# A change to a kernel

A Trainium2 kernel in Tile. Each change is traced through the code before it is run; then its result is given, and at the end why.

## The inputs

From the reference program:

~~~python
D_MODEL = 1024
BATCH = 1
SEQ = 256
DEPTH = 2
D_FF = 2816
DSA_HEADS = 4
DSA_HEAD_DIM = 128
IDX_HEADS = 8
IDX_DIM = 64
TOPK_MAX = 256
RWKV_HEADS = 8
RWKV_HEAD_DIM = 64
RWKV_WIDTH = RWKV_HEADS * RWKV_HEAD_DIM
DECAY_LORA = 64
AAA_LORA = 64
GATE_LORA = 128
RWKV_GN_EPS = 64e-5
DIFF_HEADS = 4
DIFF_QK_DIM = 64
DIFF_V_DIM = 2 * DIFF_QK_DIM
N_BRANCH = 3
BRANCH_WIDTH = 512
Q_BLOCK = 128
NORM_EPS = 1e-6
A_QKV = DSA_HEADS * DSA_HEAD_DIM
A_IQ = IDX_HEADS * IDX_DIM
DSA_SEGMENTS = (A_QKV, A_QKV, A_QKV, A_IQ, IDX_DIM, IDX_HEADS)
RWKV_SEGMENTS = (RWKV_WIDTH, RWKV_WIDTH, RWKV_WIDTH, DECAY_LORA, AAA_LORA, GATE_LORA)
DIFF_SEGMENTS = (DIFF_HEADS * 2 * DIFF_QK_DIM, DIFF_HEADS * 2 * DIFF_QK_DIM, DIFF_HEADS * DIFF_V_DIM)
GATE_COLS = N_BRANCH * D_MODEL
GROUP_SEGMENTS = (sum(DSA_SEGMENTS), sum(RWKV_SEGMENTS), sum(DIFF_SEGMENTS), GATE_COLS)
D_IN = sum(GROUP_SEGMENTS)
RWKV_STREAM = sum(RWKV_SEGMENTS)
kernel_name = 'hybrid_dsa_rwkv7_diffattn_block'
~~~

The reference program's inputs, by name, type and shape:

~~~text
x: float32 [1, 256, 1024]
ffn1_norm_pre: float32 [2, 1024]
ffn1_norm_post: float32 [2, 1024]
ffn1_w_gate: float32 [2, 1024, 2816]
ffn1_w_up: float32 [2, 1024, 2816]
ffn1_w_down: float32 [2, 2816, 1024]
mix_norm_pre: float32 [2, 1024]
mix_norm_post: float32 [2, 1024]
w_in: float32 [2, 1024, 8520]
rwkv_mu: float32 [2, 1792]
rwkv_w0: float32 [2, 512]
rwkv_w_up: float32 [2, 64, 512]
rwkv_a0: float32 [2, 512]
rwkv_a_up: float32 [2, 64, 512]
rwkv_g_up: float32 [2, 128, 512]
rwkv_k_k: float32 [2, 512]
rwkv_k_a: float32 [2, 512]
rwkv_r_k: float32 [2, 512]
rwkv_ln_w: float32 [2, 512]
rwkv_ln_b: float32 [2, 512]
diff_lambda_q1: float32 [2, 64]
diff_lambda_k1: float32 [2, 64]
diff_lambda_q2: float32 [2, 64]
diff_lambda_k2: float32 [2, 64]
diff_subln: float32 [2, 128]
w_branch: float32 [2, 3, 512, 1024]
w_out: float32 [2, 1024, 1024]
ffn2_norm_pre: float32 [2, 1024]
ffn2_norm_post: float32 [2, 1024]
ffn2_w_gate: float32 [2, 1024, 2816]
ffn2_w_up: float32 [2, 1024, 2816]
ffn2_w_down: float32 [2, 2816, 1024]
~~~

## The kernel

This version passes the check below. Parts that the changes do not touch are left out, as marked.

~~~python
import math
from contextlib import ExitStack, contextmanager
import numpy as np
import concourse.bass as bass
from concourse import mybir
F32 = mybir.dt.float32
F32R = mybir.dt.float32r
I32 = mybir.dt.int32
AF = mybir.ActivationFunctionType
OP = mybir.AluOpType
AX = mybir.AxisListType
D = 1024
T = 256
DEPTH = 2
FF = 2816
EPS = 1e-6
RING = 4
EXTRA = 7
WARM = 13, 6
LAG = 2
PLACE = {"ffn1": 8, "mix": 48, "ffn2": 8}
GN_EPS = 64e-5
CDEC = math.exp(-0.5)
C_Q, C_K, C_V, C_QI, C_KI = 0, 512, 1024, 1536, 2048
C_RW = 2120
C_DQ, C_DK, C_DV = 3912, 4424, 4936
C_G = 5448
NEG = -1.0e30
LOW = -3.0e38
USED = -3.4e38
class Block:
    def __init__(self, tc, ins, out, ctx):
        self.tc, self.nc, self.ins, self.out = tc, tc.nc, ins, out
        self.cst = self.pool(ctx, "cst")
        self.xp = self.pool(ctx, "xp")
        self.x = [None, None]
        self.hp = self.pool(ctx, "hp")
        self.rawp = self.pool(ctx, "rawp", 2)
        self.pool(ctx, "line").tile([128, 16], F32, name="line")
        self.ring = self.pool(ctx, "ring", RING)
# ... lines 41 to 45 left out
        self.pool(ctx, "line2").tile([128, 8], F32, name="line")
        self.dr = self.pool(ctx, "dr", 2, space=bass.MemoryType.DRAM)
        self.acc = self.pool(ctx, "acc", 3, space=bass.MemoryType.PSUM)
# ... lines 49 to 56 left out
    def pool(self, ctx, name, bufs=1, **kw):
        if "space" not in kw:
            kw["reuse_waits"] = "tile"
        return ctx.enter_context(self.tc.tile_pool(name=name, bufs=bufs, **kw))
    def pn(self):
        return self.tc.high_priority(offset=6000000)
    def p0(self):
        return self.tc.high_priority(offset=4000000)
    def pe(self):
        return self.tc.high_priority(offset=3000000)
    def p1(self):
        return self.tc.high_priority(offset=2000000)
    @contextmanager
    def behind(self, *ins):
        with ExitStack() as c:
            for i in ins:
                if i is not None:
                    c.enter_context(self.tc.issue_after(i.ins))
            yield
    def bank(self, pool, name="ps"):
        return pool.tile([128, 512], F32, name=name, tag="b")
    def wide(self):
        self.turn += 1
        return self.bank((self.acc, self.rwp)[self.turn % 2])
    def constants(self):
        nc, c = self.nc, self.cst
        def t(shape, name, dt=F32):
            return c.tile(shape, dt, name=name)
        jz = self.gbp.tile([128, D], F32, name="jf", tag="gb")
# ... lines 86 to 90 left out
        def cmp(name, op):
            m = t([128, 128], name)
            nc.vector.tensor_scalar(m, jf, 0.0, None, op0=op)
            return m
# ... lines 95 to 105 left out
        def blk(d, m):
            nc.gpsimd.memset(m, 1.0)
            v = m.rearrange("p (b c) -> p b c", c=d)
            nb = 128 // d
            nc.gpsimd.affine_select(out=v, in_=v, compare_op=OP.is_ge, fill=0.0, base=0,
                                    pattern=[[-d, nb], [0, d]], channel_multiplier=1)
            nc.gpsimd.affine_select(out=v, in_=v, compare_op=OP.is_ge, fill=0.0, base=d - 1,
                                    pattern=[[d, nb], [0, d]], channel_multiplier=-1)
            return m
# ... lines 115 to 127 left out
        def causal(name, keep, fill):
            m = t([128, 256], name)
            nc.gpsimd.memset(m, keep)
            nc.gpsimd.affine_select(out=m[:, 128:256], in_=m[:, 128:256], compare_op=OP.is_ge, fill=fill, base=0,
                                    pattern=[[-1, 128]], channel_multiplier=1)
            return m
        self.cmS = causal("cmS", 0.0, LOW)
        t([128, 8], "line")
    def keep_warm(self, n):
        with self.pn(), self.behind(self.tr):
            ps = self.bank(self.acc)
            for _ in range(n):
                self.nc.tensor.matmul(ps, self.zero[:, :128], self.zero, start=True, stop=True)
    def tick(self):
        for job in list(self.jobs):
            with self.p1(), self.behind(self.last, self.small):
                if next(job, job) is job:
                    self.jobs.remove(job)
    def drain(self, *jobs):
        while any(j in self.jobs for j in jobs):
            self.tick()
    def start(self, job):
        self.jobs.append(job)
        return job
    def mm(self, *a, **k):
        self.small = self.nc.tensor.matmul(*a, **k)
    def tpose(self, *a, **k):
        self.small = self.nc.tensor.transpose(*a, **k)
    def load(self, src, k, n):
        raw = self.rawp.tile([128, 2048], F32, name="raw", tag="raw")
        r = raw[:, :k * n].rearrange("p (k n) -> p k n", n=n)
        with self.p0():
            cut = k if self.dma is not None else k // 2
            for a, b in ((0, cut), (cut, k)):
                if a < b:
                    self.dma = self.nc.sync.dma_start(r[:, a:b], src[a * 128:b * 128].rearrange("(k p) n -> p k n", p=128))
        if self.after_load is not None:
            f, self.after_load = self.after_load, None
            with self.behind(self.dma):
                f()
        return r
    def split(self, src, k, n, pool=None):
        pool = pool or self.ring
        hi = pool.tile([128, 1024], F32R, name="wh", tag="wh")[:, :k * n].rearrange("p (k n) -> p k n", n=n)
        lo = pool.tile([128, 1024], F32R, name="wl", tag="wl")[:, :k * n].rearrange("p (k n) -> p k n", n=n)
        with self.p0(), self.behind(*(self.first if self.last is None else ())):
            pair = self.split_to(hi, lo, src)
        if self.last is None:
            self.first = pair
        return hi, lo
    def split_to(self, hi, lo, src):
        return self.nc.scalar.copy(hi, src), self.nc.vector.tensor_sub(lo, src, hi.bitcast(F32))
    def mm3(self, ps, xh, xl, wh, wl, first, last, weights_stationary):
        mm = self.nc.tensor.matmul
        if weights_stationary:
            mm(ps, wh, xl, start=first, stop=False)
            mm(ps, wh, xh, start=False, stop=False)
            self.last = mm(ps, wl, xh, start=False, stop=last)
        else:
            mm(ps, xl, wh, start=first, stop=False)
            mm(ps, xh, wh, start=False, stop=False)
            self.last = mm(ps, xh, wl, start=False, stop=last)
    def run_skew(self, steps, head=0, tail=0):
        n = len(steps)
        order = [(t, i, None) for t in range(2) for i in range(head)]
        order += [(t, i, None) for i in range(head, n - tail) for t in range(2)]
        order += [(t, i, b) for t in range(2) for b in range(2) for i in range(n - tail, n)]
        held = {}
        for j, (t, i, b) in enumerate(order):
            if self.later and (head and j == head - 1 or tail and j == len(order) - 2):
                self.later.pop(0)()
            if i not in held:
                wait = RING <= i < head or i >= n - tail
                held[i] = steps[i][0](self.extra if wait else self.ring)
            steps[i][1](t, held[i], b)
            self.tick()
    def steps_b(self, rows, n, ksteps, xk, psum, done=None):
# ... lines 205 to 207 left out
        def mk(k0):
            def ld(pool):
                if k0 % (2 * per) == 0:
                    kk = min(2 * per, ksteps - k0)
                    raws[0] = self.load(rows(k0, kk), kk, n)
                o = k0 % (2 * per)
                return self.split(raws[0][:, o:o + per, :], per, n, pool)
            def go(t, w, only):
                if k0 == 0:
                    ps[t] = [psum() for _ in range(nb)]
                for kk in range(per):
                    xh, xl = xk(k0 + kk, t)
                    for b in range(nb) if only is None else (only,):
                        c0, c1 = b * 512, min(n, b * 512 + 512)
                        self.mm3(ps[t][b][:, :c1 - c0], xh, xl, w[0][:, kk, c0:c1], w[1][:, kk, c0:c1],
                                 k0 + kk == 0, k0 + kk == ksteps - 1, False)
                if k0 + per == ksteps and done is not None and only in (None, nb - 1):
                    done(t, ps[t])
            return ld, go
# ... lines 227 to 229 left out
    def load_a(self, w, c0, n):
        return self.load(w[:, c0:c0 + n], 8, n)
    def gemm_a(self, raw, n, ps):
        for j in range((n + 127) // 128):
            m = min(128, n - j * 128)
            wh, wl = self.split(raw[:, :, j * 128:j * 128 + m], 8, m)
            for k in range(8):
                self.mm3(ps[:m, j * 256:(j + 1) * 256], self.hh[:, k, :], self.hl[:, k, :],
                         wh[:, k, :], wl[:, k, :], k == 0, k == 7, True)
                if k % 8 == 7:
                    self.tick()
# ... lines 241 to 254 left out
    def bcast(self, row, n, pool, tag, name):
        g = pool.tile([128, n], F32, name=name, tag=tag)
        with self.p0(), self.behind(self.dma):
            self.nc.sync.dma_start(g, bass.AP(tensor=row.tensor, offset=row.offset, ap=[[0, 128], [1, n]]))
        return g
    def rstd(self, parts, width):
        nc = self.nc
        ss = self.st.tile([128, 2], F32, name="ss")
        s = 1.0 / math.sqrt(width)
        for i, p in enumerate(parts):
            j = self.sq.tile([128, 512], mybir.dt.bfloat16, name="junk")
            nc.scalar.activation(j, p, AF.Square, scale=s, accum_out=ss[:, i:i + 1])
        r = self.st.tile([128, 1], F32, name="rstd")
        nc.gpsimd.tensor_scalar(r, ss[:, 0:1], ss[:, 1:2], EPS, op0=OP.add, op1=OP.add)
        nc.gpsimd.tensor_tensor(r, r, self.mhalf[:, 0:1], op=OP.pow)
        return r
    def pre_norm(self, t):
        nc = self.nc
        if not self.phases:
            return
        if t == 0:
# ... lines 276 to 281 left out
        with self.pn():
            xs = [self.x[t][:, h * 512:(h + 1) * 512] for h in range(2)]
            r = self.rstd(xs, D)
            for h in range(2):
                xn = self.junk.tile([128, 512], F32, name="xn")
                nc.vector.scalar_tensor_tensor(xn, xs[h], r, g[:, h * 512:(h + 1) * 512], op0=OP.mult, op1=OP.mult)
                xns.append(xn)
        def rest():
            with self.pn(), self.behind(self.last):
                for h in range(2):
                    ps = self.bank(self.atp).rearrange("p (k c) -> p k c", c=128)
                    for k in range(4):
                        self.tr = nc.tensor.transpose(ps[:, k, :], xns[h][:, k * 128:(k + 1) * 128], self.ident)
                    sl = (slice(None), slice(h * 4, h * 4 + 4), slice(t * 128, t * 128 + 128))
                    pair = self.split_to(self.hh[sl], self.hl[sl], ps)
                if self.last is None:
                    self.first = pair
# ... lines 299 to 302 left out
    def new_h(self):
        o = PLACE[self.phases[0][0]]
        self.h = self.hp.tile([128, 16 * T + 40], F32R, name="h")[:, o - 8:o - 8 + 16 * T].rearrange(
            "p (k a c) -> p k a c", k=8, a=2)
        self.hl, self.hh = self.h[:, :, 0, :], self.h[:, :, 1, :]
    def hx(self, k, t):
        s = slice(t * 128, t * 128 + 128)
        return self.hh[:, k, s], self.hl[:, k, s]
    def post_norm(self, t, ps, g, factor):
        nc = self.nc
        with self.pn():
            r = self.rstd(ps, D)
            ys = []
            for h in range(2):
                y = self.junk.tile([128, 512], F32, name="xn")
                nc.vector.scalar_tensor_tensor(y, ps[h], factor, g[:, h * 512:h * 512 + 512], op0=OP.mult, op1=OP.mult)
                ys.append(y)
            for h, y in enumerate(ys):
                s = slice(h * 512, h * 512 + 512)
                nc.vector.scalar_tensor_tensor(self.x[t][:, s], y, r, self.x[t][:, s], op0=OP.mult, op1=OP.add)
                if not self.phases:
                    nc.sync.dma_start(self.out[0, t * 128:t * 128 + 128, s], self.x[t][:, s])
        self.pre_norm(t)
    def ffn(self, l, p, ctx):
# ... lines 327 to 331 left out
        gh = [gp.tile([128, 2, T], F32R, name=f"gh{i}") for i in range(11)]
        gl = [gp.tile([128, 2, T], F32R, name=f"gl{i}") for i in range(11)]
        gate = {}
        def gate_done(t, ps):
            gate[t] = ps[0]
        def up_done(t, ps):
            with self.p1():
                a = self.junk.tile([128, 512], F32, name="xn")
                nc.scalar.activation(a, gate[t], AF.Silu)
                nc.vector.tensor_mul(a, a, ps[0])
                tr = self.bank(self.atp).rearrange("p (k c) -> p k c", c=128)
                for k in range(4):
                    nc.tensor.transpose(tr[:, k, :], a[:, k * 128:(k + 1) * 128], self.ident)
                for q in range(2):
                    s = slice(t * 128, t * 128 + 128)
                    self.split_to(gh[q][:, :, s], gl[q][:, :, s], tr[:, 2 * q:2 * q + 2, :])
        def rows(w):
            return lambda k0, k: w[k0 * 128:(k0 + k) * 128, 0:512]
        acc = self.wide
        self.run_skew(self.steps_b(rows(wg), 512, 8, self.hx, acc, gate_done)
                      + self.steps_b(rows(wu), 512, 8, self.hx, acc, up_done), head=8 if self.last is not None else 4)
        for b in range(2, 11):
            rg = self.load_a(wg, b * 256, 256)
            ru = self.load_a(wu, b * 256, 256)
            a, u = self.junk.tile([128, 512], F32, name="xn"), up.tile([128, 512], F32, name="un")
# ... lines 357 to 364 left out
        def gx(k, t):
            s = slice(t * 128, t * 128 + 128)
            return gh[k // 2][:, k % 2, s], gl[k // 2][:, k % 2, s]
        self.run_skew(self.steps_b(lambda k0, k: wd[k0 * 128:(k0 + k) * 128, :], D, 22, gx, acc,
                                   lambda t, ps: self.post_norm(t, ps, gpost, 0.5)), tail=EXTRA)
    def params(self, l):
        nc, ins, prm = self.nc, self.ins, self.prm
        rows = self.ep.tile([128, 512], F32, name="prow", tag="s")[:34, :128]
        r = 0
        with self.p0(), self.behind(self.dma):
# ... lines 375 to 377 left out
            self.wau = prm.tile([128, 512], F32, name="wau")
            nc.sync.dma_start(self.wau[0:64, :], ins["rwkv_w_up"][l])
            nc.sync.dma_start(self.wau[64:128, :], ins["rwkv_a_up"][l])
            self.gup = prm.tile([128, 512], F32, name="gup")
# ... lines 382 to 386 left out
        lq = self.ep.tile([128, 512], F32, name="lq", tag="s")[:, :256].rearrange("p (a c) -> p a c", c=64)
# ... lines 388 to 391 left out
        with self.p1():
            ps = self.bank(self.atp)
            nc.tensor.transpose(ps[:, :34], rows, self.ident[:34, :34])
            col = prm.tile([128, 34], F32, name="col")
# ... lines 396 to 398 left out
            self.omu = prm.tile([128, 14], F32, name="omu")
            nc.vector.tensor_scalar(self.omu, self.mu, -1.0, 1.0, op0=OP.mult, op1=OP.add)
            self.oka = prm.tile([128, 4], F32, name="oka")
            nc.vector.tensor_scalar(self.oka, self.k_a, -1.0, 1.0, op0=OP.mult, op1=OP.add)
            self.rkb = prm.tile([128, 4, 2], F32, name="rkb")
            nc.vector.tensor_tensor(self.rkb, self.bones[:, None, :].to_broadcast([128, 4, 2]),
                                    self.r_k[:, :, None].to_broadcast([128, 4, 2]), op=OP.mult)
            pr = self.ep.tile([128, 512], F32, name="lpr", tag="s")[:, :128].rearrange("p (a c) -> p a c", c=64)
            lv = lq.rearrange("p (a b) c -> p a b c", b=2)
            nc.vector.tensor_tensor(pr, lv[:, :, 0, :], lv[:, :, 1, :], op=OP.mult)
            e = prm.tile([128, 2], F32, name="lam2")
            nc.vector.tensor_reduce(e, pr, axis=AX.X, op=OP.add)
            self.lam2 = e
    def mixer(self, l, ctx):
# ... lines 413 to 416 left out
        for t in range(2):
            d = self.dr.tile([128, D], F32, name=f"xd{t}")
            nc.sync.dma_start(d, self.x[t])
            xd.append(d)
        acc = lambda: self.bank(self.acc)
        va, vd = (self.xp.tile([128, 2, 512], F32, name=n, tag=tag) for n, tag in (("va", "x0"), ("vd", "x1")))
        def rows(c0):
            return lambda k0, k: w[k0 * 128:(k0 + k) * 128, c0:c0 + 512]
        def keep(dst):
            def f(t, ps):
                with self.pe():
                    nc.scalar.copy(dst[:, t, :], ps[0])
            return f
        wb = ins["w_branch"][l]
        gates, mx, kept = {}, {}, {}
        def gate(n, t, h):
            if n != 1 and (n, h) != (0, 0):
                return self.ep.tile([128, 512], F32, name="g", tag="s")
            key, o = (n, t if n == 1 else 0), h if n == 1 else t
            if not o:
                kept[key] = (self.tp.tile([128, 1024], F32, name="g1", tag="qk", bufs=4) if n == 1 else
                             self.xp.tile([128, 1024], F32, name="g0", tag="x0"))
            return kept[key][:, o * 512:o * 512 + 512]
        def gate_steps(n, h, acc=acc):
            def gate_done(t, ps):
                with self.pe():
                    gates[n, t, h] = gate(n, t, h)
                    nc.scalar.copy(gates[n, t, h], ps[0])
            return self.steps_b(rows(C_G + n * D + h * 512), 512, 8, self.hx, acc, gate_done)
        self.ep = self.pool(ctx, "ep", 10, side="right")
        with ExitStack() as c0:
            self.extra = self.pool(c0, "extra", 3)
            self.run_skew(self.steps_b(rows(C_V), 512, 8, self.hx, self.wide, keep(va))
                          + gate_steps(2, 0, self.wide), head=8)
        self.yp = self.pool(ctx, "yp")
        self.y2 = self.pool(ctx, "y2")
        c2 = ExitStack()
        c2.__enter__()
        self.tp = self.pool(c2, "tp", 2)
        c1 = ExitStack()
        c1.__enter__()
        self.rs = self.pool(c1, "rs", 2, side="right")
        self.lp = self.pool(c1, "lp", 12, side="right")
        self.arp = self.pool(c1, "arp", 4, side="right")
        self.params(l)
        def cols(c0, tag):
            d = self.tp.tile([128, 4, T], F32, name=tag, tag="qk", bufs=4)
            for b in range(2):
                raw = self.load_a(w, c0 + b * 256, 256)
                ps = acc()
                self.gemm_a(raw, 256, ps)
                with self.pe():
                    nc.scalar.copy(d[:, 2 * b:2 * b + 2, :], ps.rearrange("p (j c) -> p j c", c=T))
            return d
        self.gp = None
        st = {}
        st["qi"] = cols(C_QI, "qi")
        raw = self.load_a(w, C_KI, 72)
        ps = acc()
        self.gemm_a(raw, 72, ps)
        with self.pe():
            st["kw"] = self.tp.tile([128, 512], F32, name="kw", tag="rl", bufs=1)[:72, :T]
            nc.scalar.copy(st["kw"], ps[:72, :T])
        dsa = self.start(self.dsa(st, va))
        rwkv = self.rwkv_in(w, l, st)
        st["q"] = cols(C_Q, "q")
        st["k"] = cols(C_K, "k")
        self.run_skew(self.steps_b(rows(C_DV), 512, 8, self.hx, acc, keep(vd)))
        st["dq"] = cols(C_DQ, "dq")
        while "scored" not in st:
            self.tick()
        st["dk"] = cols(C_DK, "dk")
        diff = self.start(self.diff(st, vd))
        def pieces(y):
            return lambda k, t: tuple(p[k // 2][:, k % 2, t * 128:t * 128 + 128] for p in y)
        def proj_steps(n, y, prev=None, keep=False, last=False, acc=acc):
            def proj_done(h):
                def f(t, ps):
                    with self.p1():
                        g = gates[n, t, h]
                        nc.vector.tensor_mul(g, g, ps[0])
                        if prev is not None:
                            p = gates[prev, t, h]
                            nc.vector.tensor_add(p if keep else g, g, p)
                        if last:
                            tr = self.bank(self.atp).rearrange("p (k c) -> p k c", c=128)
                            for k in range(4):
                                nc.tensor.transpose(tr[:, k, :], g[:, k * 128:(k + 1) * 128], self.ident)
                            mx[t, h] = [self.ep.tile([128, 4, 128], F32R, name=n, tag="s") for n in ("mh", "ml")]
                            self.split_to(*mx[t, h], tr)
                return f
            out = []
            for h in range(2):
                src = lambda k0, k, h=h: wb[n, k0 * 128:(k0 + k) * 128, h * 512:h * 512 + 512]
                out += self.steps_b(src, 512, 4, pieces(y), acc, proj_done(h))
            return out
        def open_gates(*ns):
            for (n, _, _), g in gates.items():
                if n in ns:
                    nc.scalar.activation(g, g, AF.Sigmoid)
        for n, h in ((0, 0), (0, 1), (1, 0), (1, 1), (2, 1)):
            self.run_skew(gate_steps(n, h))
            if (n, h) == (1, 0):
                with self.p1():
                    open_gates(0)
        self.run_skew(proj_steps(0, st["ya"]))
        self.drain(rwkv)
        c1.__exit__(None, None, None)
        self.gp = self.pool(ctx, "gp", side="right")
        yb = self.new_y(self.gp)
        with self.p1():
            for i in range(2):
                self.split_to(yb[0][i], yb[1][i], st["yb"][:, 2 * i:2 * i + 2, :])
        with self.p1(), self.behind(self.exp):
            open_gates(1, 2)
        self.run_skew(proj_steps(1, yb, prev=0, keep=True))
        self.drain(dsa, diff)
        for t in range(2):
            self.x[t] = self.xp.tile([128, D], F32, name=f"xr{t}", tag=f"x{t}")
            nc.sync.dma_start(self.x[t], xd[t])
        gpost = self.bcast(ins["mix_norm_post"][l], D, self.gbp, "gb", "gpost")
        c2.__exit__(None, None, None)
        self.extra = self.pool(ctx, "extra", EXTRA)
        steps = proj_steps(2, st["yc"], prev=0, last=True, acc=self.wide)
        wo = ins["w_out"][l]
        steps += self.steps_b(lambda k0, k: wo[k0 * 128:(k0 + k) * 128, :], D, 8,
                              lambda k, t: tuple(p[:, k % 4, :] for p in mx[t, k // 4]), self.wide,
                              lambda t, ps: self.post_norm(t, ps, gpost, 1.0))
        self.run_skew(steps, tail=EXTRA)
    def new_y(self, pool):
        return [[pool.tile([128, 2, T], F32R, name=n, tag="y", bufs=8 if pool is self.gp else 4) for _ in range(2)]
                for n in ("yh", "yl")]
    def softmax(self, lm, n, S, name):
        nc = self.nc
        nm = self.st.tile([128, 4], F32, name="nm" + name)
        sm = self.st.tile([128, 4], F32, name="sm" + name)
        nc.vector.tensor_reduce(nm[:, :n], lm, axis=AX.X, op=OP.max, negate=True)
        for i in range(n):
            self.exp = nc.scalar.activation(lm[:, i, :], lm[:, i, :], AF.Exp, bias=nm[:, i:i + 1], accum_out=sm[:, i:i + 1])
        nc.vector.reciprocal(sm[:, :n], sm[:, :n])
        return sm
    def dsa(self, st, va):
        nc = self.nc
        qi, kw = st["qi"], st["kw"]
        ki = self.tp.tile([128, T], F32, name="ki", bufs=1)
        ps = self.bank(self.atp)
        self.mm(ps[:, :T], self.id2, kw[0:64, :], start=True, stop=True)
        nc.scalar.copy(ki, ps[:, :T])
        wi = self.tp.tile([128, 2, 8], F32, name="wi", bufs=1)
        ps = self.bank(self.atp)
        for t in range(2):
            self.tpose(ps[:, t * 8:t * 8 + 8], kw[64:72, t * 128:t * 128 + 128], self.ident[64:72, 64:72])
        nc.scalar.mul(wi, ps[:, :16].rearrange("p (t h) -> p t h", h=8), 8 ** -0.5)
        sel = []
        for t in range(2):
            S = 128 * (t + 1)
            o = 256 - S
            ts = slice(t * 128, t * 128 + 128)
            sc = self.tp.tile([128, S], F32, name="sc", tag="sc", bufs=2)
            for g in range(2):
                yield
                pss = [self.bank(self.atp)[:, :2 * S].rearrange("p (j s) -> p j s", s=S) for _ in range(2)]
                for j in range(2):
                    for b in range(2):
                        rw = slice(b * 64, b * 64 + 64)
                        self.mm(pss[b][:, j, :], qi[rw, 2 * g + j, ts], ki[rw, :S], start=True, stop=True)
                for b, ps in enumerate(pss):
                    rl = self.tp.tile([128, 512], F32, name="rl", tag="rl", bufs=1)[:, :2 * S].rearrange("p (j s) -> p j s", s=S)
                    nc.scalar.activation(rl, ps, AF.Relu, scale=0.125)
                    for j in range(2):
                        src = self.cmS[:, o:] if g == b == j == 0 else sc
                        head = 2 * (2 * g + j) + b
                        nc.vector.scalar_tensor_tensor(sc, rl[:, j, :], wi[:, t, head:head + 1], src,
                                                       op0=OP.mult, op1=OP.add)
            for _ in range(8):
                m8 = self.st.tile([128, 8], F32, name="m8")
                nc.vector.max(m8, sc)
                nc.vector.match_replace(sc, m8, sc, USED)
            nc.vector.tensor_scalar(sc, sc, USED, NEG, op0=OP.not_equal, op1=OP.mult)
            nc.vector.tensor_add(sc, sc, self.cmS[:, o:])
            sel.append(sc)
        st["scored"] = True
        while "k" not in st:
            yield
        q, k = st["q"], st["k"]
        pt0 = self.tp.tile([128, 4, T], F32, name="pt0", tag="pt0", bufs=1)
        pt1 = self.tp.tile([128, 4, 128], F32, name="pt1", tag="pt1", bufs=1)
        for t in range(2):
            S = 128 * (t + 1)
            ts = slice(t * 128, t * 128 + 128)
            lm = self.tp.tile([128, 1024], F32, name="lm", tag="lm", bufs=1)[:, :4 * S].rearrange("p (j s) -> p j s", s=S)
# ... lines 608 to 615 left out
            for h in range(4):
                nc.scalar.mul(lm[:, h, :], lm[:, h, :], rs[:, h:h + 1])
            for _ in range(LAG + t):
                yield
            for s in range(t + 1):
# ... lines 621 to 636 left out
    def diff(self, st, vd):
        nc = self.nc
        while "attended" not in st:
            yield
        q, k = st["dq"], st["dk"]
# ... lines 642 to 645 left out
        lam = self.prm.tile([128, 1], F32, name="lam")
        nc.vector.tensor_scalar(lam, e[:, 0:1], e[:, 1:2], self.li, op0=OP.subtract, op1=OP.add)
        for t in range(2):
            S = 128 * (t + 1)
            o = 256 - S
            ts = slice(t * 128, t * 128 + 128)
            pt0 = self.tp.tile([128, 4, 128], F32, name="dpt0", tag="pt0", bufs=1)
            pt1 = self.tp.tile([128, 4, 128], F32, name="dpt1", tag="pt1", bufs=1) if t else None
            for h2 in range(2):
                lm = self.tp.tile([128, 1024], F32, name="lm", tag="lm", bufs=1)[:, :4 * S].rearrange(
# ... lines 656 to 667 left out
                for j in range(2):
                    p0, p1 = lm[:, j, :], lm[:, 2 + j, :]
                    nc.vector.tensor_scalar(p1, p1, rs[:, 2 + j:3 + j], lam, op0=OP.mult, op1=OP.mult)
                    nc.vector.scalar_tensor_tensor(p0, p0, rs[:, j:j + 1], p1, op0=OP.mult, op1=OP.subtract)
                for _ in range(2 * LAG):
                    yield
                for s in range(t + 1):
# ... lines 675 to 686 left out
            ss = self.st.tile([128, 4], F32, name="dss")
            for h in range(4):
                j = self.sq.tile([128, 512], mybir.dt.bfloat16, name="junk")
# ... lines 690 to 692 left out
            yt = self.junk.tile([128, 512], F32, name="yt", tag="xn").rearrange("p (h c) -> p h c", c=128)
            for h in range(4):
                nc.vector.scalar_tensor_tensor(yt[:, h, :], ps[:, h, :], ss[:, h:h + 1], self.sub,
                                               op0=OP.mult, op1=OP.mult)
            yts.append(yt)
            yield
        for _ in range(2 * LAG):
            yield
        while self.gp is None:
            yield
        y = st["yc"] = self.new_y(self.gp)
        for t, yt in enumerate(yts):
            yield
            ps = self.bank(self.atp).rearrange("p (h c) -> p h c", c=128)
            for h in range(4):
                self.tpose(ps[:, h, :], yt[:, h, :], self.ident)
            for i in range(2):
                sl = (slice(None), slice(None), slice(t * 128, t * 128 + 128))
                self.split_to(y[0][i][sl], y[1][i][sl], ps[:, 2 * i:2 * i + 2, :])
    def rwkv_in(self, w, l, st):
        nc = self.nc
        def shifted(dst, m0):
            raw = self.load_a(w, C_RW + m0 * 128, 256)
            ps = self.bank(self.acc)
            self.gemm_a(raw, 256, ps)
            with self.pe():
                for j in range(2):
                    z, p = dst[j], ps[:, j * T:(j + 1) * T]
                    nc.scalar.mul(z, p, self.omu[:, m0 + j:m0 + j + 1])
                    nc.vector.scalar_tensor_tensor(z[:, 1:T], p[:, 0:T - 1], self.mu[:, m0 + j:m0 + j + 1], z[:, 1:T],
                                                   op0=OP.mult, op1=OP.add)
        wa = self.rs.tile([128, T], F32, name="wa", bufs=1)
        sg = self.rs.tile([128, T], F32, name="sg", bufs=1)
        shifted([wa, sg], 12)
        strip = self.rs.tile([128, 16, 16], F32, name="strip", tag="q", bufs=8)
        halves = [dict(hf=hf, sg=sg) for hf in range(2)]
        self.start(self.rwkv_lora(halves, wa, sg))
        for hf, h in enumerate(halves):
            for n, m0 in (("k", 4), ("v", 8), ("r", 0)):
                d = self.ep.tile([128, 2, T], F32, name=n, tag="s")
                shifted([d[:, 0, :], d[:, 1, :]], m0 + 2 * hf)
                h[n] = d
            if hf == 0:
                self.start(self.rwkv_pre(h, strip))
        def job():
            yield from self.rwkv_pre(halves[1], strip)
            while "ready" not in halves[0]:
                yield
            Z = yield from self.rwkv_solve(list(zip(halves[0]["up"], halves[1]["up"])), strip)
            yield from self.rwkv(halves, Z, l, st)
        return self.start(job())
    def rwkv_lora(self, halves, wa, sg):
        nc = self.nc
        nc.scalar.activation(wa[0:64, :], wa[0:64, :], AF.Tanh)
        nc.scalar.activation(sg, sg, AF.Sigmoid)
        for hf, h in enumerate(halves):
            yield
            if hf:
                pair = self.yp.tile([128, 4, T], F32, name="lora", tag="yb")
                h["sw"], h["a"] = pair[:, 0:2, :], pair[:, 2:4, :]
            else:
                for n in ("sw", "a"):
                    h[n] = self.ep.tile([128, 2, T], F32, name=n, tag="s")
            pss = [self.bank(self.rwp).rearrange("p (j c) -> p j c", c=T) for _ in range(2)]
            for j in range(2):
                pr = 2 * hf + j
                for ps, rows in zip(pss, (slice(0, 64), slice(64, 128))):
                    self.mm(ps[:, j, :], self.wau[rows, pr * 128:pr * 128 + 128], wa[rows, :],
                                     start=True, stop=True)
            for dst, ps, bias in ((h["sw"], pss[0], self.w0), (h["a"], pss[1], self.a0)):
                for j in range(2):
                    nc.scalar.activation(dst[:, j, :], ps[:, j, :], AF.Sigmoid, bias=bias[:, 2 * hf + j:2 * hf + j + 1])
    def rwkv_pre(self, h, strip):
        nc = self.nc
        hf, r, k, v, sw, a = (h[n] for n in ("hf", "r", "k", "v", "sw", "a"))
        E = lambda name: self.ep.tile([128, 2, T], F32, name=name, tag="s")
        vt = h["vt"] = self.rs.tile([128, 2, 256], F32, name="vt", bufs=2)
        ps = self.bank(self.rwp).rearrange("p (c j x) -> p c j x", c=2, j=2)
        for c in range(2):
            for j in range(2):
                self.tpose(ps[:, c, j, :], v[:, j, c * 128:c * 128 + 128], self.ident)
        nc.scalar.copy(vt, ps.rearrange("p c j x -> p c (j x)"))
        kk, sq = E("kk"), E("sq")
        kks = [self.k_k[:, 2 * hf + j:2 * hf + j + 1] for j in range(2)]
        for j in range(2):
            nc.scalar.activation(sq[:, j, :], k[:, j, :], AF.Square, scale=kks[j])
        for j in range(2):
            nc.scalar.mul(kk[:, j, :], k[:, j, :], kks[j])
        for _ in range(LAG):
            yield
        nb = self.bank(self.rwp)
        for c in range(2):
            for j in range(2):
                self.mm(nb[:, c * 4 + j * 2:c * 4 + j * 2 + 2], sq[:, j, c * 128:c * 128 + 128], self.bones,
                                 start=True, stop=True)
        rn = self.st.tile([128, 8], F32, name="rn")
        nc.vector.tensor_scalar_max(rn, nb[:, :8], 1e-24)
        nc.gpsimd.tensor_tensor(rn, rn, self.mhalf, op=OP.pow)
        rnb = [self.rs.tile([128, 256], F32, name="rnb", tag="q", bufs=8) for _ in range(2)]
        for c in range(2):
            nc.gpsimd.tensor_copy(rnb[c].rearrange("p (h x) -> p h x", x=64),
                                  rn[:, c * 4:c * 4 + 4, None].to_broadcast([128, 4, 64]))
        kp = E("kp")
        for j in range(2):
            i = 2 * hf + j
            nc.vector.tensor_scalar(kp[:, j, :], a[:, j, :], self.k_a[:, i:i + 1], self.oka[:, i:i + 1],
                                    op0=OP.mult, op1=OP.add)
        nc.vector.tensor_mul(kp, kp, k)
        rk = E("rk")
        nc.vector.tensor_mul(rk, r, kp)
        for _ in range(2 * LAG):
            yield
        nb = self.bank(self.rwp)
        for c in range(2):
            for j in range(2):
                self.mm(nb[:, c * 4 + j * 2:c * 4 + j * 2 + 2], rk[:, j, c * 128:c * 128 + 128],
                                 self.rkb[:, 2 * hf + j, :], start=True, stop=True)
        bn = h["bn"] = self.rs.tile([128, 8], F32, name="bn", bufs=2)
        nc.vector.tensor_copy(bn, nb[:, :8])
        cs = E("cs")
        for j in range(2):
            for c in range(2):
                s = slice(c * 128, c * 128 + 128)
                nc.vector.tensor_tensor_scan(cs[:, j, s], self.one.to_broadcast([128, 128]), sw[:, j, s], 0.0,
                                             op0=OP.mult, op1=OP.add)
        cm = self.rs.tile([128, 4], F32, name="cm", bufs=2)
        c4 = cs.rearrange("p j (c x) -> p (j c) x", x=128)
        nc.vector.tensor_copy(cm, c4[:, :, 63])
        nc.vector.tensor_tensor(c4, c4, cm[:, :, None].to_broadcast([128, 4, 128]), op=OP.subtract)
        nc.vector.tensor_sub(sw, cs, sw)
        sp = h["sp"] = self.rs.tile([128, 2], F32, name="sp", bufs=2)
        cmv = cm.rearrange("p (j c) -> p j c", c=2)
        dsum = self.rs.tile([128, 2], F32, name="dsum", bufs=2)
        nc.vector.tensor_add(dsum, cs[:, :, 127], cmv[:, :, 1])
        yield
        ps = self.bank(self.rwp).rearrange("p (j c) -> p j c", c=T)
        for j in range(2):
            for c in range(2):
                self.tpose(ps[:, j, c * 128:c * 128 + 128], rnb[c][:, j * 128:j * 128 + 128], self.ident)
        nc.vector.tensor_mul(kk, kk, ps)
        nc.vector.tensor_mul(a, a, kk)
        nc.scalar.activation(sp, dsum, AF.Exp, scale=-CDEC)
        e2 = E("e2")
        nc.scalar.activation(e2, cs, AF.Exp, scale=CDEC)
        nc.scalar.activation(sw, sw, AF.Exp, scale=-CDEC)
        nc.scalar.activation(cs, cs, AF.Exp, scale=-CDEC)
        bk = self.gbp.tile([128, 2, 2, T], F32, name=f"bk{hf}", tag="gb")
        beta, kappa = h["beta"], h["kappa"] = bk[:, 0], bk[:, 1]
        nc.vector.tensor_mul(beta, a, e2)
        ar = h["ar"] = [self.arp.tile([128, 2, 2, 128], F32, name=f"ar{c}", tag="s") for c in range(2)]
        for c in range(2):
            s = slice(c * 128, c * 128 + 128)
            nc.vector.scalar_tensor_tensor(ar[c][:, :, 0, :], kk[:, :, s], -1.0, sw[:, :, s], op0=OP.mult, op1=OP.mult)
        for _ in range(2 * LAG):
            yield
        h["up"] = [self.lp.tile([128, 4, 128], F32, name=f"up{i}", tag="s") for i in range(3)]
        yield
        pss = [self.bank(self.rwp).rearrange("p (u x) -> p u x", x=128) for _ in range(2)]
        for u in range(4):
            c, j = u // 2, u % 2
            for b in range(2):
                rw = slice(b * 64, b * 64 + 64)
                self.mm(pss[b][:, u, :], ar[c][rw, j, 0, :], beta[rw, j, c * 128:c * 128 + 128], start=True, stop=True)
        for b, ps in enumerate(pss):
            if b:
                yield
            L = self.lp.tile([128, 4, 128], F32, name="L", tag="s")
            nc.vector.tensor_tensor(L, ps, self.mstrict[:, None, :].to_broadcast([128, 4, 128]), op=OP.mult)
            tmp = self.lp.tile([128, 4, 128], F32, name="tmp", tag="s")
            nc.vector.tensor_tensor(tmp, L, self.diag16[:, None, :].to_broadcast([128, 4, 128]), op=OP.mult)
            q = 2 * hf + b
            nc.vector.tensor_reduce(strip[:, 4 * q:4 * q + 4, :], tmp.rearrange("p u (g x) -> p u x g", x=16),
                                    axis=AX.X, op=OP.add)
            for i, up in enumerate(h["up"]):
                d = 16 << i
                nc.gpsimd.tensor_copy(up[:, 2 * b:2 * b + 2].rearrange("p v (e b x) -> p (v e) b x", e=2, x=d),
                                      L.rearrange("p u (b h x) -> p u b h x", h=2, x=d)[:, :, :, 0, :])
        nc.vector.tensor_mul(kappa, kp, e2)
        for c in range(2):
            s = slice(c * 128, c * 128 + 128)
            nc.vector.tensor_tensor(ar[c][:, :, 1, :], r[:, :, s], cs[:, :, s], op=OP.mult)
        h["ready"] = True
    def rwkv_solve(self, Ls, strip):
        nc = self.nc
        S = lambda name: self.rs.tile([128, 16, 16], F32, name=name, tag="q", bufs=8)
        d1 = self.dr.tile([16, 128, 16], F32, name="d1")
        nc.sync.dma_start(d1.rearrange("u t c -> t u c"), strip)
        lb, X, XT, pr = S("lb"), S("X"), S("XT"), S("pr")
        nc.sync.dma_start(lb, d1.rearrange("u (b i) c -> (u b) i c", i=16))
        nc.vector.memset(X, 0.0)
        nc.vector.memset(X.rearrange("p i c -> p (i c)")[:, 0:256:17], 1.0)
        for i in range(1, 16):
            p = pr[:, :i, :i]
            nc.vector.tensor_tensor(p, X[:, :i, :i].rearrange("p j c -> p c j"),
                                    lb[:, i:i + 1, :i].to_broadcast([128, i, i]), op=OP.mult)
            nc.vector.tensor_reduce(X[:, i, :i], p, axis=AX.X, op=OP.add)
            if i % 2 == 0:
                    yield
        nc.vector.tensor_copy(XT, X.rearrange("p i c -> p c i"))
        d2 = self.dr.tile([16, 128, 16], F32, name="d2")
        nc.sync.dma_start(d2.rearrange("u (b i) c -> (u b) i c", i=16), XT)
        zs = S("zs")
        nc.sync.dma_start(zs, d2.rearrange("u t c -> t u c"))
        d3 = self.dr.tile([1024, 16], F32, name="d3")
        nc.sync.dma_start(d3.rearrange("(b i) c -> b i c", i=16), X[0:128:2])
        xs = self.rs.tile([128, 8, 16], F32, name="xs", tag="q", bufs=8)
        nc.sync.dma_start(xs, d3.rearrange("(v p) c -> p v c", p=128))
        d16 = self.diag16.rearrange("p (b x) -> p b x", x=16)[:, None, :, :].to_broadcast([128, 4, 8, 16])
        even = self.even.rearrange("p b h x -> p (b h) x")[:, None].to_broadcast([128, 4, 8, 16])
        Zs, Ts = [], []
        for _ in range(LAG):
            yield
        for q in range(4):
            Zs.append(self.ep.tile([128, 4, 128], F32, name="Z", tag="s"))
            with self.behind(self.attended):
                nc.vector.tensor_tensor(Zs[q].rearrange("p u (g x) -> p u g x", x=16),
                                        zs[:, 4 * q:4 * q + 4, None, :].to_broadcast([128, 4, 8, 16]), d16, op=OP.mult)
            if q > 1:
                Ts.append(self.ep.tile([128, 4, 128], F32, name="T", tag="s"))
                nc.vector.tensor_tensor(Ts[-1].rearrange("p v (g x) -> p v g x", x=16),
                                        xs[:, 4 * q - 8:4 * q - 4, None, :].to_broadcast([128, 4, 8, 16]), even, op=OP.mult)
            yield
        for i, mask in enumerate(self.lev):
            d = 16 << i
            half = lambda x, h: x.rearrange("p u (b h x) -> p u b h x", h=2, x=d)[:, :, :, h, :]
            flat = lambda x, n: x[:, 2 * n:2 * n + 2].rearrange("p v (e b x) -> p (v e) b x", e=2, x=d)
            Ws = []
            for g in range(2):
                yield
                if i:
                    zc = self.ep.tile([128, 4, 128], F32, name="zc", tag="s")
                    for e in range(2):
                        nc.scalar.copy(flat(zc, e), half(Zs[2 * g + e], 0))
                    ps = self.bank(self.rwp).rearrange("p (v x) -> p v x", x=128)
                    for n in range(4):
                        self.tpose(ps[:, n, :], zc[:, n, :], self.ident)
                    nc.scalar.copy(Ts[g], ps)
                ps = self.bank(self.rwp).rearrange("p (v x) -> p v x", x=128)
                for n in range(4):
                    u = 2 * (n % 2)
                    self.mm(ps[:, n, :], Ls[i][g][:, n, :], half(Zs[2 * g + n // 2][:, u:u + 2], 1),
                                     start=True, stop=True)
                W = self.lp.tile([128, 4, 128], F32, name="W", tag="s")
                nc.vector.tensor_tensor(W, ps, mask[:, None].to_broadcast([128, 4, 128]), op=OP.mult)
                Ws.append(W)
            for g in range(2):
                yield
                m = 64 if i == 2 else 128
                ps = self.bank(self.rwp).rearrange("p (v x) -> p v x", x=128)
                for n in range(4):
                    self.mm(ps[:, n, :], Ts[g][:, n, :], Ws[g][:, n, :], start=True, stop=True)
                for e in range(2):
                    z = half(Zs[2 * g + e][:m], 1)
                    nc.vector.tensor_add(z, z, flat(ps[:m], e))
        return Zs
    def rwkv(self, halves, Z, l, st):
        nc = self.nc
        L4 = lambda name: self.lp.tile([128, 512], F32, name=name, tag="s")
        Q = lambda name: self.rs.tile([128, 256], F32, name=name, tag="q", bufs=8)
        psb = lambda: self.bank(self.rwp)
        for hf, h in enumerate(halves):
            yield
            ps = psb().rearrange("p (b j x) -> p b j x", b=2, j=2)
            for b, src in enumerate((h["beta"], h["kappa"])):
                for j in range(2):
                    self.tpose(ps[:, b, j, :], src[:, j, 0:128], self.ident)
            h["bk"] = L4("bk").rearrange("p (b j x) -> p b j x", b=2, j=2)
            nc.scalar.copy(h["bk"], ps)
            h["ln"] = L4("ln").rearrange("p (a x) -> p a x", a=2)
            h["ytr"], h["mb"] = [], []
            for i, n in enumerate(("ln_w", "ln_b")):
                row = self.ins[f"rwkv_{n}"][l, hf * 256:hf * 256 + 256]
                nc.sync.dma_start(h["ln"][:, i, :], bass.AP(tensor=row.tensor, offset=row.offset, ap=[[0, 128], [1, 256]]))
            pss = [psb().rearrange("p (u x) -> p u x", x=128) for _ in range(2)]
            for u in range(4):
                c, j = u // 2, u % 2
                for b in range(2):
                    rw = slice(b * 64, b * 64 + 64)
                    self.mm(pss[b][:, u, :], h["beta"][rw, j, c * 128:c * 128 + 128], h["ar"][c][rw, j, 1, :],
                                     start=True, stop=True)
            for ps in pss:
                m = L4("mb").rearrange("p (u x) -> p u x", x=128)
                nc.vector.tensor_tensor(m, ps, self.mT[:, 1:2].to_broadcast([128, 4, 128]), op=OP.mult)
                h["mb"].append(m)
        for c in range(2):
            s = slice(c * 128, c * 128 + 128)
            for hf, h in enumerate(halves):
                yield
                ar, kappa = h["ar"][c], h["kappa"]
                h["lk"] = []
                pss = [psb().rearrange("p (j a x) -> p j a x", j=2, a=2) for _ in range(2)]
                for j in range(2):
                    for b in range(2):
                        rw = slice(b * 64, b * 64 + 64)
                        self.mm(pss[b][:, j], kappa[rw, j, s], ar[rw, j], start=True, stop=True)
                for ps in pss:
                    m = L4("lk").rearrange("p (j a x) -> p j a x", j=2, a=2)
                    nc.vector.tensor_tensor(m, ps, self.mT[:, None].to_broadcast([128, 2, 2, 128]), op=OP.mult)
                    h["lk"].append(m)
            for hf, h in enumerate(halves):
                yield
                ar, vt, lk = h["ar"][c], h["vt"], h["lk"]
                ps = psb()[:, :256]
                for j in range(2):
                    if c:
                        self.mm(ps[:, j * 128:j * 128 + 128], ar[:, j, 0, :], h["S1"][:, j, :],
                                         start=True, stop=False)
                    for p in range(2):
                        o = slice(j * 128 + p * 64, j * 128 + p * 64 + 64)
                        self.mm(ps[:, o], lk[p][:, j, 0, :], vt[:, c, o], start=c == 0, stop=c == 0 or p == 1)
                h["R"] = Q("R")
                nc.scalar.copy(h["R"], ps)
            for hf, h in enumerate(halves):
                yield
                ps = psb()[:, :256]
                for u in range(4):
                    o = slice(u * 64, u * 64 + 64)
                    self.mm(ps[:, o], Z[2 * hf + u % 2][:, 2 * c + u // 2, :], h["R"][:, o], start=True, stop=True)
                h["U"] = Q("U")
                nc.scalar.copy(h["U"], ps)
            if c == 0:
                for hf, h in enumerate(halves):
                    yield
                    bk, U, vt = h["bk"], h["U"], h["vt"]
                    ps = psb()[:, :256].rearrange("p (j x) -> p j x", x=128)
                    for j in range(2):
                        js = slice(j * 128, j * 128 + 128)
                        self.mm(ps[:, j, :], bk[:, 0, j, :], U[:, js], start=True, stop=False)
                        self.mm(ps[:, j, :], bk[:, 1, j, :], vt[:, 0, js], start=False, stop=True)
                    h["S1"] = Q("S1").rearrange("p (j x) -> p j x", x=128)
                    for j in range(2):
                        nc.vector.scalar_tensor_tensor(h["S1"][:, j, :], ps[:, j, :], h["sp"][:, j:j + 1], self.bd,
                                                       op0=OP.mult, op1=OP.mult)
            for hf, h in enumerate(halves):
# ... lines 1027 to 1039 left out
                mean = self.st.tile([128, 4], F32, name="mean")
# ... lines 1041 to 1046 left out
                var = self.st.tile([128, 4], F32, name="var")
# ... lines 1048 to 1059 left out
                h["ytr"].append(yc)
        for _ in range(2 * LAG):
            yield
        y = st["yb"] = self.yp.tile([128, 4, T], F32, name="yb", tag="yb")
# ... lines 1064 to 1070 left out
def hybrid_block(tc, ins, out, phases=None):
    nc = tc.nc
    with ExitStack() as ctx:
# ... lines 1074 to 1077 left out
        def load_x(t):
            b.x[t] = b.xp.tile([128, D], F32, name=f"x{t}", tag=f"x{t}")
            with b.p0():
                nc.sync.dma_start(b.x[t], x[t * 128:t * 128 + 128, :])
        def second():
            with b.behind(*b.first):
                b.pre_norm(1)
            b.later.pop()()
# ... lines 1086 to 1097 left out
_INS = ["x", "ffn1_norm_pre", "ffn1_norm_post", "ffn1_w_gate", "ffn1_w_up", "ffn1_w_down", "mix_norm_pre",
# ... lines 1099 to 1102 left out
_OUTS = [((1, T, D), "float32")]
def kernel(**inputs):
# ... lines 1105 to 1111 left out
    for name in _INS:
        a = _np.ascontiguousarray(inputs[name])
        arrays[f"in_{name}_dram"] = a
        args[name] = nc.dram_tensor(f"in_{name}_dram", a.shape, _mybir.dt.from_np(a.dtype), kind="ExternalInput").ap()
    outs = []
    for i, (shape, dtype) in enumerate(_OUTS):
        dt = _mybir.dt.from_np(_np.dtype(dtype))
        outs.append(nc.dram_tensor(f"out_{i}_dram", shape, dt, kind="ExternalOutput").ap())
# ... lines 1120 to 1124 left out
~~~

## The check

Each version is built for the chip and then run in the instruction-level simulator with its race detector on. The run must end, and the outputs must be finite and agree with the reference within bounds. A version can fail by a data race, a semaphore race, a deadlock, NaN or inf, wrong values, a read of memory that it has not written, or a refusal by the build. The simulator fills memory that was never written with NaN and refuses most reads of bytes that still belong to an earlier tile. Tile gives a tile its slot at its first write; tiles of one tag take their slots in the order in which the code first writes them, while other ready work may be reordered; a deadlock over slots is found when the kernel is built.

## Change 1, to the kernel above

~~~diff
--- before.py
+++ after.py
@@ -514,9 +514,9 @@
             for (n, _, _), g in gates.items():
                 if n in ns:
                     nc.scalar.activation(g, g, AF.Sigmoid)
-        for n, h in ((0, 0), (0, 1), (1, 0), (1, 1), (2, 1)):
+        for n, h in ((1, 0), (1, 1), (0, 0), (0, 1), (2, 1)):
             self.run_skew(gate_steps(n, h))
-            if (n, h) == (1, 0):
+            if (n, h) == (0, 1):
                 with self.p1():
                     open_gates(0)
         self.run_skew(proj_steps(0, st["ya"]))
@@ -778,7 +778,7 @@
             nc.scalar.activation(sq[:, j, :], k[:, j, :], AF.Square, scale=kks[j])
         for j in range(2):
             nc.scalar.mul(kk[:, j, :], k[:, j, :], kks[j])
-        for _ in range(LAG):
+        for _ in range(LAG + 1):
             yield
         nb = self.bank(self.rwp)
         for c in range(2):
@@ -900,7 +900,7 @@
         d16 = self.diag16.rearrange("p (b x) -> p b x", x=16)[:, None, :, :].to_broadcast([128, 4, 8, 16])
         even = self.even.rearrange("p b h x -> p (b h) x")[:, None].to_broadcast([128, 4, 8, 16])
         Zs, Ts = [], []
-        for _ in range(LAG):
+        for _ in range(2 * LAG):
             yield
         for q in range(4):
             Zs.append(self.ep.tile([128, 4, 128], F32, name="Z", tag="s"))
@@ -935,6 +935,8 @@
                 W = self.lp.tile([128, 4, 128], F32, name="W", tag="s")
                 nc.vector.tensor_tensor(W, ps, mask[:, None].to_broadcast([128, 4, 128]), op=OP.mult)
                 Ws.append(W)
+            if not i:
+                yield
             for g in range(2):
                 yield
                 m = 64 if i == 2 else 128
~~~

### Trace

1. The diff, hunk by hunk.
 - mixer: gate order becomes (1,0),(1,1),(0,0),(0,1),(2,1), and `open_gates(0)` follows (0,1). It touches tags "qk" (g1), "x0" (g0) and ep "s" (gate (0,1)).
 - rwkv_pre: `LAG + 1`, so 3 yields instead of 2 after the `sq`/`kk` writes. It moves every later first write of ep "s" in each half.
 - rwkv_solve: `2 * LAG`, so 4 yields instead of 2 before `Zs`.
 - rwkv_solve: one more yield at level 0.
 No shape, bank or semaphore is edited.

2. Gate order. g1 is the sixth and seventh tile of "qk" (bufs=4) after qi, q, k, dq, dk, in both versions, so it takes the slots of q and k. g0 takes va's slot, now later. Both `open_gates(0)` keys are written when it runs, because (0,1) is the last of n=0. This closes on the printed loops.

3. Ticks, numbered from the start of `rwkv_in`. `gemm_a` on 256 columns ticks twice. wa/sg use ticks 1-2; half 0 k, v, r use 3-8; `rwkv_pre` of half 0 starts and first runs at 9. Half 1 k, v, r use 9-14, each written after its second tick. `job()` first runs at 15; q uses 15-18, k 19-22, DV 23-30, dq 31-34, dk 35-38, and each gate run 8.

4. Do the solve delays collide with the gates? Before, Z tiles appear at 37-40 and the last zc at 51; gate (0,1) writes after 52 and 53. Now Z comes at 40-43 and the last zc at 55, while gate (0,1) writes after 68 and 69, by which time solve has ended (57). Held by trace order: g20 x2, Z x4, T x2, plus one zc: 9 of 10. The reorder covers this delay.

5. What does the added yield in `rwkv_pre` do to the order of first writes in ep "s" (10 slots)?
 - Before, half 0: sq, kk at 9; kp, rk at 11; `cs` at 15. In tick 15 the job list runs half 0 before `job()`, so cs0 precedes sq1, kk1.
 - After: kp0, rk0 at 12; yields at 12-15; cs0 at 16. `job()` still runs first at 15.
 - New order: k1, kp0, rk0, v1, r1, sq1, kk1, cs0, e2_0, kp1. So sq1 and kk1 now come ahead of cs0.

6. Does the old order fit? After cs0, with v0, sq0, k0, rk0, v1 gone, the live tiles are g20 (t=0,1), r0, sw0, a0, kk0, kp0, k1, r1, cs0: exactly 10. sq1 and kk1 then take slots from kk0 and sw0, freed by the `ar` writes, which need cs0. sq1's matmul frees one for e2_0. It fits.

7. The new order.
 - r1 can take the slot v1 leaves after its transpose at tick 15, and sq1 that of rk0 after its matmul at 16.
 - kk1 must wait for sq1, which the `nb` matmul traced at 18 frees. That matmul needs sq1, `bones` and a PSUM bank, and none of these needs cs0.
 - Live now: g20 x2, r0, sw0, a0, kk0, kp0, k1, r1, kk1, which is 10. cs0 is the eleventh.

8. Can any of the ten leave without cs0?
 - g20 stays until `proj_steps(2, ...)`.
 - r0 stays until `nc.vector.tensor_tensor(ar[c][:, :, 1, :], r[:, :, s], cs[:, :, s]`, which reads cs0.
 - sw0 feeds the scan that writes cs0, then `nc.vector.tensor_sub(sw, cs, sw)`.
 - kk0 stays until `ar[c][:, :, 0, :]`, which reads that sw.
 - a0 and kp0 stay until beta and kappa, which read e2, an Exp of cs0.
 - k1 stays until `nc.vector.tensor_mul(kp, kp, k)` of half 1, whose kp1 is first written after cs0 in the same tag.
 - r1 stays until rk1, which needs kp1.
 - kk1 stays until half 1's ar, later still.
 None can be freed. sw1 and a1 sit in yp and lend nothing. Reordering other ready work does not help, since first writes of one tag keep code order.

9. Could a left-out line change the count? params' tiles (prow, lq, lpr) precede these; left-out reads there would end before half 0. The tick counts use only the printed `gemm_a` and `rwkv_in`.

10. Weighing: hunks 1, 3 and 4 close. Hunk 2 moves cs0 behind sq1 and kk1, and the ep slots close into a cycle on every schedule. The forecast is a slot deadlock, found at build.

Verdict before the run: it deadlocks (chance of passing: 6 in 100).

### Result

The version deadlocked.

~~~text
DeadlockException: Deadlock detected!
Tile cs_2838 (needed by I-2839, InstTensorScalarPtr from kernel.py::816) is waiting for a slot of tag 's' of pool 'ep' (bufs=10); all of that tag's slots are held by a_2341, g_1871, g_1924, k_2535, kk_2574, kk_2797, kp_2684, r_2471, r_2694, sw_2340.
Tile xr1_4769 (needed by I-4770, InstDMACopy from kernel.py::536) is waiting for a slot of tag 'x1' of pool 'xp' (bufs=1); all of that tag's slots are held by vd_1759.
Tile g1_3712 (needed by I-3713, InstTensorCopy from kernel.py::444) is waiting for a slot of tag 'qk' of pool 'tp' (bufs=4); all of that tag's slots are held by dk_3451, dq_3308, k_2947, q_2758.
Tile ps_3774 (needed by I-3775, InstMatmult from kernel.py::187) is waiting for a slot of tag 'b' of pool 'acc' (bufs=3); all of that tag's slots are held by ps_3617, ps_3629, ps_3767.
Tile wh_3959 (needed by I-3961, InstTensorCopy from kernel.py::179) is waiting for a slot of tag 'wh' (without tag= or offset=, a tile's tag is its name) of pool 'ring' (bufs=4); all of that tag's slots are held by wh_3763, wh_3788, wh_3829, wh_3893.
Tile raw_4164 (needed by I-4165, InstDMACopy from kernel.py::163) is waiting for a slot of tag 'raw' (without tag= or offset=, a tile's tag is its name) of pool 'rawp' (bufs=2); all of that tag's slots are held by raw_3957, raw_4047.
If the tiles on a line above must be live at the same time, raise bufs= for their tag or give some of them another tag.
  line 1122, in kernel: with _tile.TileContext(nc) as tc:
~~~

## Trying a fix

Steps 5, 7 and 8 found it. cs_2838 is the eleventh tile of 'ep' (bufs=10), and kk_2797 is half 1's tile that now precedes it. `LAG + 1` set it off; the later wait in `rwkv_pre` must return the tick so cs0 comes first.

~~~diff
--- before.py
+++ after.py
@@ -801,5 +801,5 @@
         rk = E("rk")
         nc.vector.tensor_mul(rk, r, kp)
-        for _ in range(2 * LAG):
+        for _ in range(2 * LAG - 1):
             yield
         nb = self.bank(self.rwp)
~~~

kp0 and rk0 stay at tick 12, still ahead of v1, and cs0 returns to 15, ahead of sq1 and kk1. Half 1's cs stays at 21, so the ep order in `rwkv_pre` is the original one. Z tiles come at 39-42 and the last zc at 54, well before gate (0,1). The remaining risk is g1 taking q's and k's slots earlier, which the deadlock may have masked; DSA attention likely ends before that write. Chance of passing: 85 in 100.

The patched version passed the check.

The run confirms that the order is cured with the three added waits and the gate order kept; the patched version was not run on a chip. It gives up one yield between the `rk` write and its `nb` matmul, so half 0's `cs` is not delayed. No hunk was tested alone. The forecast's worry about q and k, a guess at left-out attention lines, did not come true. Both halves run `rwkv_pre`, so no other place needs mending.

## Why change 1 failed

The deciding rule is the check's: tiles of one tag are first written in code order, so a later tile cannot take a slot ahead of an earlier one. Before the change the two waits in `rwkv_pre` put half 0's `cs` in tick 15, and `tick` runs half 0's job ahead of `job()`. The first writes of half 1's `sq` and `kk` therefore came after it, and could wait for the slots that it helped to free.

On a chip. The build stops while the instructions are being ordered, so no program exists and nothing reaches a chip.

The trace in hindsight. The forecast was right, and steps 5, 7 and 8 decided it.

Step 2 is false in "This closes on the printed loops": no printed line of `dsa` reads q, k or va for the attention, so when their slots come free rests on left-out lines.

Step 8 is false in "r1 stays until rk1": half 1's `ar[c][:, :, 1, :]` reads r again later, so r1 stays longer, which only tightens the cycle.

Step 9 is false in "The tick counts use only the printed `gemm_a` and `rwkv_in`": the counts 23-30, 68 and 69 of steps 3 and 4 come from `run_skew` over `steps_b`, partly left out. Ticks 9 to 18, which decide, do rest on printed lines.

The patched version keeps the changed gate order, `LAG + 1` and the two longer waits in `rwkv_solve`, and together they pass this check.

To carry over. When a yield is added to or taken from one of several interleaved generators sharing a tag, list the tag's first writes tick by tick again. Then check that whatever now comes ahead of a tile leaves it a slot that does not depend on that tile.
